# A change to a kernel

A Trainium2 kernel in raw Bass. Each change is traced through the code before it is run; then its result is given, and at the end why.

## The inputs

From the reference program:

~~~python
D_MODEL = 2048
BATCH = 1
SEQ = 256
DEPTH = 2
DEC_BATCH = 8
DEC_SEQ = 8
PAST_LEN = 2048
PAGE_SIZE = 128
N_MIXERS = 2
N_POOL_LAYERS = (DEPTH + 1) // 2
N_MLSTM_LAYERS = DEPTH // 2
POOL_WINDOWS = (2, 4, 8, 16)
N_POOL_GROUPS = len(POOL_WINDOWS)
POOL_GROUP_DIM = D_MODEL // N_POOL_GROUPS
POOL_BUF = max(POOL_WINDOWS) - 1
MLSTM_HEADS = 4
QK_DIM = D_MODEL // 2
V_DIM = D_MODEL
QK_HEAD_DIM = QK_DIM // MLSTM_HEADS
V_HEAD_DIM = V_DIM // MLSTM_HEADS
MLSTM_IN_DIM = 2 * QK_DIM + 2 * V_DIM + 2 * MLSTM_HEADS
CHUNK = 64
GATE_CAP = 15.0
D_FF = 4 * D_MODEL
EPS = 1e-6
kernel_name = "hybrid_pool_mlstm_decoder_step"
_drawn_inputs = setup_inputs
def setup_inputs(seed: int = 0) -> dict:
    key = jax.random.key(seed)
    ks = jax.random.split(key, 20)
    nrm = jax.random.normal
    f32 = jnp.float32
    b_i = 0.1 * nrm(ks[10], (N_MLSTM_LAYERS, MLSTM_HEADS), f32)
    b_f = jnp.linspace(3.0, 6.0, MLSTM_HEADS, dtype=f32)[None, :] + 0.1 * nrm(ks[11], (N_MLSTM_LAYERS, MLSTM_HEADS), f32)
    return {
        "x_prompt": nrm(ks[0], (BATCH, SEQ, D_MODEL), f32),
        "x_sample": nrm(ks[1], (DEC_BATCH, DEC_SEQ, D_MODEL), f32),
        "state_pool": nrm(ks[2], (N_POOL_LAYERS, DEC_BATCH, POOL_BUF, D_MODEL), f32),
        "state_mlstm_C": 0.05 * nrm(ks[3], (N_MLSTM_LAYERS, DEC_BATCH, MLSTM_HEADS, QK_HEAD_DIM, V_HEAD_DIM), f32),
        "state_mlstm_n": 0.1 * nrm(ks[4], (N_MLSTM_LAYERS, DEC_BATCH, MLSTM_HEADS, QK_HEAD_DIM), f32),
        "state_mlstm_m": nrm(ks[5], (N_MLSTM_LAYERS, DEC_BATCH, MLSTM_HEADS), f32),
        "norm_mix": 1.0 + 0.02 * nrm(ks[6], (DEPTH, D_MODEL), f32),
        "norm_ffn": 1.0 + 0.02 * nrm(ks[7], (DEPTH, D_MODEL), f32),
        "norm_final": 1.0 + 0.02 * nrm(ks[8], (D_MODEL,), f32),
        "pool_w": nrm(ks[9], (N_POOL_LAYERS, N_POOL_GROUPS, POOL_GROUP_DIM, POOL_GROUP_DIM), f32) * POOL_GROUP_DIM ** -0.5,
        "pool_scale": 1.0 + 0.02 * nrm(ks[12], (N_POOL_LAYERS, D_MODEL), f32),
        "mlstm_w_in": nrm(ks[13], (N_MLSTM_LAYERS, D_MODEL, MLSTM_IN_DIM), f32) * D_MODEL ** -0.5,
        "mlstm_b_gate": jnp.concatenate([b_i, b_f], axis=-1),
        "mlstm_head_norm": 1.0 + 0.02 * nrm(ks[14], (N_MLSTM_LAYERS, V_DIM), f32),
        "mlstm_w_out": nrm(ks[15], (N_MLSTM_LAYERS, V_DIM, D_MODEL), f32) * V_DIM ** -0.5,
        "ffn_w_up": nrm(ks[16], (DEPTH, D_MODEL, D_FF), f32) * D_MODEL ** -0.5,
        "ffn_w_down": nrm(ks[17], (DEPTH, D_FF, D_MODEL), f32) * D_FF ** -0.5,
    }
def setup_inputs(seed=0):
    import zlib
    import numpy as np
    out = dict(_drawn_inputs(seed))
    spreads = {}
    factors = {}
    for name, (base, spread) in spreads.items():
        noise = np.random.default_rng([zlib.crc32(name.encode()), seed]).standard_normal(out[name].shape)
        drawn = base * np.exp(spread * noise) if base else spread * noise
        out[name] = __import__('jax').numpy.asarray(drawn.astype(out[name].dtype))
    for name, factor in factors.items():
        out[name] = (out[name] * factor).astype(out[name].dtype)
    return out
~~~

## The kernel

This version passes the check below. Parts that the changes do not touch are left out, as marked.

~~~python
from contextlib import ExitStack
import numpy as np
import concourse.bass as bass
from concourse import mybir
F32 = mybir.dt.float32
F32R = mybir.dt.float32r
ACT = mybir.ActivationFunctionType
ALU = mybir.AluOpType
P = 128
D = 2048
KT = D // P
TP, NSEQ, TS = 256, 8, 8
NS = NSEQ * TS
T = TP + NS
TT = 3
ROWS = (P, P, NS)
EPS = 1e-6
RING = 4
CK = 2
NC = 512
MT = NC // P
CH = KT // CK
LEAD = 3
GROUPS = 4
PAD = 15
B0, B1, BS, BP = 0, P + 16, 2 * P + 16, 2 * P + 16 + NS
B_ALL = BP + NS
# ... lines 28 to 32 left out
D_FF = 4 * D
SLICES = D_FF // D
# ... lines 35 to 38 left out
def chunk_no(s, c):
    return s * CH + (2 * GROUPS + c)
def used(s, c):
    return s * (CH + MT - 1) + (5 * GROUPS + (c + 1 if c < CH - 1 else CH + MT - 1))
def tile_done(s, m):
    return s * (CH + MT - 1) + (5 * GROUPS + CH + m)
# ... lines 45 to 54 left out
def tiles_out(s, m):
    return s * MT + (MT * GROUPS + m + 1)
def fill_list():
    prep = lambda h: [("turn", h, t) for t in range(TT)] + [("rows", h, 0), ("score", h, 0)]
# ... lines 59 to 80 left out
def bc(ap, shape):
    return ap.unsqueeze(1).broadcast_to(shape)
def build(nc, A, O):
    with ExitStack() as ctx:
# ... lines 85 to 89 left out
        def sem(name):
            return ctx.enter_context(nc.semaphore(name))
        hT = sb("hT", [P, KT, T])
        w_raw = sb("w_raw", [P, RING, CK, NC])
        w_hi = sb("w_hi", [P, RING, CK, NC], F32R)
        w_lo = sb("w_lo", [P, RING, CK, NC], F32R)
        ident = sb("ident", [P, P])
# ... lines 97 to 99 left out
        seqmask = sb("seqmask", [P, TT, 1 + NSEQ])
# ... lines 101 to 107 left out
        xcol = sb("xcol", [P, 4])
        rcol = sb("rcol", [P, 4])
# ... lines 110 to 112 left out
        with ExitStack() as r:
            xrow = sb("xrow", [P, TT, D], F32, r)
            gain = sb("gain", [P, D], F32, r)
# ... lines 116 to 123 left out
        with ExitStack() as r:
            band = sb("band", [P, GROUPS, B_ALL], F32, r)
            srow = sb("srow", [P, D], F32, r)
            junk = sb("junk", [P, D], F32, r)
            u = sb("u", [P, TT, D], F32, r)
        with ExitStack() as r:
# ... lines 130 to 133 left out
            with ExitStack() as r2:
                scan_p = [head_rows(f"scan_p{i}", [P + TP], r2) for i in range(2)]
                scan_s = [head_rows(f"scan_s{i}", [NSEQ, 4 + TS], r2) for i in range(2)]
# ... lines 137 to 144 left out
            yrow = sb("yrow", [P, TT, D], F32, r)
        with ExitStack() as r:
# ... lines 147 to 158 left out
            qwm = sb("qwm", [P, 2, NSEQ * (NS + TS)], F32, r)
# ... lines 160 to 162 left out
            nrow = gates_n[0:1 + NSEQ, 0:HEADS * DK]
            gates = gates_n[GP:GP + HEADS, :]
            cols = sb("cols", [P, 6, HEADS], F32, r)
            dect = sb("dect", [1 + NSEQ, HEADS], F32, r)
        rden, r2b, hss = (rv, rden_odd), sqt, acc
# ... lines 168 to 175 stand in the diff
        c_in = [sem(f"c_in{i}") for i in range(3)]
        c_out = [sem(f"c_out{i}") for i in range(3)]
        pool_out = sem("pool_out")
        outs = sem("outs")
        y_out = sem("y_out")
        consts = sem("consts")
        w_hi_ok = sem("w_hi_ok")
        w_lo_ok = sem("w_lo_ok")
        gemm = sem("gemm")
        evicted = sem("evicted")
# ... lines 186 to 192 stand in the diff
        dve = sem("dve_chain")
        pool_c = sem("pool_chain")
        act_c = sem("act_chain")
        vec_turned = sem("vec_turned")
# ... lines 197 to 248 left out
        w_up = [A["ffn_w_up"][i].rearrange("(c t p) n -> c p t n", t=CK, p=P) for i in range(2)]
        w_down = [A["ffn_w_down"][i].rearrange("(s c t p) n -> s c p t n", c=CH, t=CK, p=P) for i in range(2)]
        w_qkvo = A["mlstm_w_in"][0].rearrange("(c t p) n -> c p t n", t=CK, p=P)
        w_out = A["mlstm_w_out"][0].rearrange("(c t p) n -> c p t n", t=CK, p=P)
        w_pool = A["pool_w"][0].rearrange("g (c t p) n -> g c p t n", t=CK, p=P)
        w_gate = A["mlstm_w_in"][0].rearrange("(k p) n -> p k n", p=P)[:, :, 2 * HEADS * DK + 2 * D:]
        c_dram = A["state_mlstm_C"][0].rearrange("b h (t p) n -> b h p t n", p=P)
# ... lines 256 to 259 left out
        def tok(t):
            return slice(t * P, t * P + ROWS[t])
# ... lines 262 to 269 left out
        def seqs(row, a=0):
            return row[:, a + TP:a + T].rearrange("h (b t) -> h b t", t=TS)
        def scan(eng, link, op):
            for n in range(8):
                w, a, b = 1 << n, scan_p[n % 2], scan_p[1 - n % 2]
                link(eng.tensor_tensor(b[:, P:], a[:, P:], a[:, P - w:P + TP - w], op))
            for n in range(3):
                w, a, b = 1 << n, scan_s[n % 2], scan_s[1 - n % 2]
                link(eng.tensor_tensor(b[:, :, 4:], a[:, :, 4:], a[:, :, 4 - w:4 + TS - w], op))
# ... lines 279 to 289 stand in the diff
                src = src.rearrange("(k p) -> k p", p=P) if len(src.shape) == 1 else src.rearrange("l (k p) -> (l k) p", p=P)
                sp.dma_start(vrow[at:at + src.shape[0], :], src).then_inc(vecs_in, 16)
            def load(s, c, src):
                sp.wait_ge(w_lo_ok, chunk_no(s, c) - RING + 1)
                sp.dma_start(w_raw[:, c % RING], src).then_inc(w_in[c % RING], 16)
            def state_load(h, b):
                if b > 1:
                    sp.wait_ge(c_out[c_slot(b)], 16 * (c_stores(h, b) - 1))
                elif h:
                    sp.wait_ge(c_out[c_slot(b)], 16 * c_stores(h - 1, b + 6))
                sp.dma_start(cst[:, c_slot(b)], c_dram[b, h]).then_inc(c_in[c_slot(b)], 16)
            def state_store(h, b):
                if b == "prompt":
                    sp.wait_ge(drained, FILL["updp", h, 0])
                    sp.wait_ge(drained_a, ACT_FILL["updp", h, 0])
                    sp.dma_start(c_new_p[h], cst[:, 0]).then_inc(c_out[0], 16)
                else:
                    sp.wait_ge(drained, FILL["upd", h, b])
                    sp.dma_start(c_new[b, h], cst[:, c_slot(b)]).then_inc(c_out[c_slot(b)], 16)
            for g in range(GROUPS):
                for c in range(2):
                    n = 2 * g + c
                    if n >= RING:
                        sp.wait_ge(w_lo_ok, n - RING + 1)
                    sp.dma_start(w_raw[:, n % RING], w_pool[g, c]).then_inc(w_in[n % RING], 16)
                if g == 2:
                    sp.wait_ge(u_ok, TT * GROUPS)
                    sp.dma_start(O["pool_prompt"][0, 0], u[P - PAD:P, 1, :]).then_inc(pool_out, 16)
                    for b in range(NSEQ):
                        sp.dma_start(O["pool_sample"][0, b, PAD - TS:, :], u[b * TS:(b + 1) * TS, 2, :]).then_inc(pool_out, 16)
                    sp.dma_start(O["pool_sample"][0, :, 0:PAD - TS, :], A["state_pool"][0, :, TS:PAD, :]).then_inc(pool_out, 16)
            def ffn(layer, s0):
                with sp.Fori(0, SLICES) as sl:
                    with sp.Fori(0, MT) as j:
                        for c in range(CH):
                            load(s0 + sl * 8 + j, c, w_up[layer][c][:, :, bass.ds(sl * D + j * NC, NC)])
                    with sp.Fori(0, MT) as j:
                        for c in range(CH):
                            load(s0 + 4 + sl * 8 + j, c, w_down[layer][sl, c][:, :, bass.ds(j * NC, NC)])
            ffn(0, S_FFN0)
            with sp.Fori(0, 8) as j:
                for c in range(CH):
                    load(S_QKV + j, c, w_qkvo[c][:, :, bass.ds(j * NC, NC)])
            sp.wait_ge(op_lo_ok, 2 * KT)
            sp.wait_ge(a_lo_ok, SLICES * KT)
            for b in range(2):
                state_load(0, b)
            for q in range(HEADS + 1):
                for c in range(CH):
                    if q < HEADS:
                        load(S_O + q, c, w_qkvo[c][:, :, (8 + q) * NC:(9 + q) * NC])
                    else:
                        load(S_OUT, c, w_out[c][:, :, 0:NC])
# ... lines 343 to 352 left out
            with sp.Fori(1, MT) as j:
                for c in range(CH):
                    load(S_OUT + j, c, w_out[c][:, :, bass.ds(j * NC, NC)])
            ffn(1, S_FFN1)
            for n, halves in enumerate(zip(ACT_HALVES, DVE_HALVES)):
                for done, (t, half) in zip((y_done_a, y_done_d), halves):
                    sp.wait_ge(done, n + 1)
                    y = O["y_prompt"][0, t * P:(t + 1) * P, :] if t < 2 else O["y_sample"].rearrange("b t d -> (b t) d")
                    cut = slice(half * D // 2, (half + 1) * D // 2)
                    sp.dma_start(y[:, cut], yrow[0:ROWS[t], t, cut]).then_inc(y_out, 16)
            for i in range(3):
                sp.wait_ge(c_out[i], 16 * 3 * HEADS)
            sp.wait_ge(pool_out, 16 * (2 + NSEQ))
            sp.wait_ge(outs, 16 * 4)
            sp.wait_ge(y_out, 16 * 2 * TT)
        @block.gpsimd
        def _(pool):
            n_chain = [0]
            def link(ins):
                n_chain[0] += 1
                ins.then_inc(pool_c, 1)
                pool.wait_ge(pool_c, n_chain[0])
            def select(ap, pattern, cm, base=0, op=ALU.is_ge, fill=0.0):
                link(pool.affine_select(out=ap, in_=ap, compare_op=op, fill=fill, base=base, pattern=pattern,
                                        channel_multiplier=cm))
            link(pool.memset(xcol[:, :], 1.0))
            link(pool.memset(ident[:, :], 0.0))
            pool.affine_select(out=ident[:, :], in_=ident[:, :], compare_op=ALU.not_equal, fill=1.0, base=0,
# ... lines 381 to 406 stand in the diff
            link(pool.memset(causal_s[:, :], 0.0))
            select(causal_s[:, :], [[1, NS]], -1, fill=NEG)
            select(causal_s[:, :].rearrange("p (b t) -> p b t", t=TS), [[-TS, NSEQ], [0, TS]], 1, fill=NEG)
            link(pool.memset(seqmask[:, :, :], 0.0))
            link(pool.memset(seqmask[:, 0:2, 0:1], 1.0))
            link(pool.memset(seqmask[:, 2, 1:], 1.0))
            for at in (0, NS):
                select(seqmask[at:at + NS, 2, 1:], [[-TS, NSEQ]], 1)
                select(seqmask[at:at + NS, 2, 1:], [[TS, NSEQ]], -1, base=TS - 1)
            link(pool.memset(sel[:, :, :], 0.0))
            select(sel[:, :, :], [[-1, HEADS], [0, P]], 1, op=ALU.not_equal, fill=1.0)
            with nc.allow_non_contiguous_dma("a few values"):
                pool.dma_start(bgate[:, :], A["mlstm_b_gate"][0].rearrange("(g h) -> h g", h=HEADS)).then_inc(small_in, 16)
                pool.dma_start(m0[:, :], A["state_mlstm_m"][0].rearrange("b h -> h b")).then_inc(small_in, 16)
            def squares(j, base, tiles=KT):
                if j:
                    pool.wait_ge(r_inv, 2 * j)
                link(pool.memset(acc[:, :], 0.0))
                for k in range(tiles):
                    pool.wait_ge(evicted, base + k + 1)
                    pool.tensor_tensor(sqt[:, :], hT[:, k, :], hT[:, k, :], ALU.mult).then_inc(sq_ok, 1)
                    pool.wait_ge(sq_ok, KT * j + k + 1)
                    pool.tensor_tensor(acc[:, :], acc[:, :], sqt[:, :], ALU.add).then_inc(ssq_ok, 1)
# ... lines 430 to 436 left out
            def hidden_tiles(first, s, k0):
                for m in range(MT):
# ... lines 439 to 441 left out
                    pool.tensor_tensor(sq[:, m % 2], relu[:, m], relu[:, m], ALU.mult).then_inc(a_sq_ok, 1)
                    pool.wait_ge(a_sq_ok, first + m + 1)
                    pool.wait_ge(a_hi_ok, first + m + 1)
                    pool.tensor_tensor(lo, sq[:, m % 2:m % 2 + 1], hi.bitcast(F32), ALU.subtract).then_inc(a_lo_ok, 1)
# ... lines 446 to 454 left out
            for n, at in enumerate((GP, 64)):
                pool.tensor_tensor(gw_lo[:, :, at:at + HEADS], gw_raw[:, :, n * HEADS:(n + 1) * HEADS],
                                   gw_hi[:, :, at:at + HEADS].bitcast(F32), ALU.subtract).then_inc(gw_lo_ok, 1)
            squares(1, MT * GROUPS + MT * (S_QKV - MT))
# ... lines 459 to 462 left out
            pool.dma_start(nrow[1:, :], A["state_mlstm_n"][0].rearrange("b h d -> b (h d)")).then_inc(small_in, 16)
            pool.wait_ge(tanh_ok, 4)
            scan(pool, link, ALU.add)
            link(pool.tensor_copy(nbrow[:, 0:TP], scan_p[0][:, P:]))
            link(pool.tensor_copy(seqs(nbrow), scan_s[1][:, :, 4:]))
            link(pool.tensor_scalar(grow[:, :], grow[:, :], CAP, None, ALU.mult))
            link(pool.tensor_tensor(grow[:, :], grow[:, :], nbrow[:, :], ALU.add))
# ... lines 470 to 475 left out
            m0b = m0[:, :].unsqueeze(2).broadcast_to([HEADS, NSEQ, TS])
            last_s = seqs(mrow)[:, :, TS - 1]
            last_p = mrow[:, TP - 1:TP]
            link(pool.memset(gates[:, R_DEC:R_WK], 0.0))
            link(pool.tensor_scalar(gates[:, R_NEGM:R_E], mrow[:, :], -1.0, None, ALU.mult))
            link(pool.tensor_tensor(gates[:, R_E:R_WI], nbrow[:, :], mrow[:, :], ALU.subtract))
            link(pool.tensor_tensor(gates[:, R_WI:R_DEC].rearrange("h (b t) -> h b t", t=TS), m0b, seqs(mrow), ALU.subtract))
            link(pool.tensor_scalar(gates[:, R_DEC:R_DEC + 1], last_p, -1.0, None, ALU.mult))
            link(pool.tensor_tensor(gates[:, R_DEC + 1:R_DEC + 1 + NSEQ], m0[:, :], last_s, ALU.subtract))
            link(pool.tensor_tensor(gates[:, R_WK:R_WK + TP], grow[:, 0:TP], last_p.broadcast_to([HEADS, TP]), ALU.subtract))
            link(pool.tensor_tensor(seqs(gates, R_WK), seqs(grow),
                                    last_s.unsqueeze(2).broadcast_to([HEADS, NSEQ, TS]), ALU.subtract))
            link(pool.tensor_tensor(mnew[:, 0:1], last_p, nbrow[:, TP - 1:TP], ALU.subtract))
            link(pool.tensor_tensor(mnew[:, 1:], last_s, seqs(nbrow)[:, :, TS - 1], ALU.subtract))
# ... lines 490 to 495 left out
            def weigh_keys(h):
                pool.wait_ge(drained, FILL["turn", h, 2])
                kp, ks = kvp[:, :, DV:], kvs[:, h % 2, DV:]
                pool.tensor_tensor(kp, kp, cols[:, 1:4:2, h].unsqueeze(2).broadcast_to([P, 2, DK]),
                                   ALU.mult).then_inc(kw_ok, 1)
                pool.tensor_scalar(ks, ks, cols[:, 5, h:h + 1], None, ALU.mult).then_inc(kw_ok, 1)
            def head_squares(h):
                pool.wait_ge(att_s, h + 1)
                s4 = qkv[:, sq_block(h):sq_block(h) + 4, :]
                link(pool.tensor_tensor(s4, att(h), att(h), ALU.mult))
                link(pool.tensor_tensor(s4[:, 0:2], s4[:, 0:2], s4[:, 2:4], ALU.add))
                if h:
                    pool.wait_ge(x3_filled, X3_USES[f"ms{h - 1}"])
                pool.tensor_tensor(hss[:, :], s4[:, 0], s4[:, 1], ALU.add).then_inc(hss_ok, 1)
# ... lines 510 to 522 left out
            squares(2, MT * GROUPS + MT * S_OUT)
            ffn(1, S_FFN1)
            squares(3, MT * GROUPS + MT * (S_END - MT), KT - MT)
        @block.scalar
        def _(act):
# ... lines 528 to 536 left out
            def slab(s, after=None, mid=None, last=False):
# ... lines 538 to 541 left out
                    elif not last:
                        split(s + 1, c - CH)
                    if mid and i in mid:
                        mid[i]()
                for m in range(MT):
# ... lines 547 to 553 stand in the diff
                act.wait_ge(consts, 1)
                if t:
                    act.wait_ge(x_sq, t)
                act.activation(junk[0:ROWS[t], :], xrow[0:ROWS[t], t, :], ACT.Square,
# ... lines 558 to 568 stand in the diff
                act.activation(op_hi[:, k, :], hT[:, k, :], ACT.Copy, scale=scale).then_inc(op_hi_ok, 1)
            def d_hi(g):
                for i in range(MT):
                    act.wait_ge(d_ok, MT * g + i + 1)
                    act.activation(a_hi[:, MT * g + i, :], X[i][:, 0:T], ACT.Copy).then_inc(d_hi_ok, 1)
# ... lines 574 to 576 left out
            act.wait_ge(u_ok, TT * GROUPS)
            for g in range(GROUPS):
                for n in (2 * g + LEAD, 2 * g + LEAD + 1):
                    split_pool(n) if n < 8 else split(0, n - 8)
                if g + 2 < GROUPS:
# ... lines 582 to 595 left out
            def ffn(layer, s0, rj):
                f0 = KT * SLICES * layer
                slab(s0, hidden(s0, f0, 0), {6: lambda: root(rj, Rb[:, :], rv[:, :])})
# ... lines 599 to 611 left out
            for j in range(MT):
                s = S_QKV - MT + j
                slab(s, norm_op(s, 1, V_MIX + KT))
                if j == 0:
                    act.wait_ge(small_in, 48)
                    act.wait_ge(gw_lo_ok, 2)
                    for n, at in enumerate((GP, 64)):
                        act.activation(gw_hi[:, :, at:at + HEADS], gw_raw[:, :, n * HEADS:(n + 1) * HEADS],
                                       ACT.Copy).then_inc(gw_hi_ok, 1)
            slab(S_QKV, None, {6: lambda: root(2, Rb[:, :], rv[:, :])})
# ... lines 622 to 628 left out
            act.activation(scan_s[0][:, :, 4:], gz[:, 1, TP:].rearrange("h (b t) -> h b t", t=TS), ACT.Ln,
# ... lines 630 to 634 left out
            def prep(h, i):
                p = h % 2
                if i < TT:
# ... lines 638 to 640 left out
                elif i == TT:
# ... lines 642 to 646 left out
            slab(S_QKV + 7, None, {i + 1: (lambda i=i: prep(0, i)) for i in range(TT + 1)})
            def root2(h):
                act.wait_ge(r2_inv, h + 1)
                act.activation(r2b[:, :], r2b[:, :], ACT.Sqrt).then_inc(r2_ok, 1)
# ... lines 651 to 658 left out
            for h in range(HEADS):
# ... lines 660 to 665 left out
                for c in range(CH):
# ... lines 667 to 675 left out
                    if h + 1 < HEADS and 1 <= c <= TT + 1:
# ... lines 677 to 704 left out
            def keep(j):
                act.wait_ge(y_turned, j + 1)
                act.activation(yrow[:, 0, j * NC:(j + 1) * NC], X[0][:, :], ACT.Copy).then_inc(y_kept_a, 1)
                act.activation(yrow[0:NS, 2, j * NC:(j + 1) * NC], X[2][0:NS, :], ACT.Copy).then_inc(y_kept_a, 1)
            def end_square(m):
                act.wait_ge(evicted, tiles_out(S_END - 1, m))
                act.activation(relu[:, m, :], hT[:, KT - MT + m, :], ACT.Square).then_inc(sq_end, 1)
            act.wait_ge(a_lo_ok, 2 * SLICES * KT)
            for j in range(MT):
                slab(S_END - MT + j, end_square if j == MT - 1 else None, {2: lambda: keep(j - 1)} if j else None,
# ... lines 715 to 721 stand in the diff
                y = yrow[0:ROWS[t], t, half * D // 2:(half + 1) * D // 2]
                act.activation(y, y, ACT.Copy, scale=rcol[0:ROWS[t], t:t + 1]).then_inc(y_done_a, 1)
        @block.vector
        def _(v):
            n_chain = [0]
            def link(ins):
                n_chain[0] += 1
                ins.then_inc(dve, 1)
                v.wait_ge(dve, n_chain[0])
            def lo_of(slot):
                v.tensor_tensor(w_lo[:, slot], w_raw[:, slot], w_hi[:, slot].bitcast(F32), ALU.subtract).then_inc(w_lo_ok, 1)
# ... lines 733 to 738 left out
            def slab(s, evict, mid=None, last=False):
# ... lines 740 to 745 left out
                    if mid and i in mid:
                        mid[i]()
                for m in range(MT):
                    v.wait_ge(gemm, tile_done(s, m))
# ... lines 750 to 763 stand in the diff
                    v.wait_ge(d_hi_ok, k + 1)
                    v.tensor_tensor(a_lo[:, k, :], X[i][:, 0:T], a_hi[:, k, :].bitcast(F32), ALU.subtract).then_inc(d_lo_ok, 1)
            def op_split(j, k, col):
                v.wait_ge(op_hi_ok, KT * j + k + 1)
# ... lines 768 to 777 stand in the diff
            normalised(1)
            split_pool(0)
            d_lo(0)
            normalised(2)
# ... lines 782 to 785 left out
            for g in range(GROUPS):
                for n in (2 * g + LEAD, 2 * g + LEAD + 1):
                    split_pool(n) if n < 8 else split(0, n - 8)
                for m in range(MT):
                    k = MT * g + m
                    v.wait_ge(gemm, pool_tile(g, m))
                    v.scalar_tensor_tensor(out=hT[:, k, :], in0=G[:, m, 0:T], scalar=vec(V_SCALE + k), in1=hT[:, k, :],
                                           op0=ALU.mult, op1=ALU.add).then_inc(evicted, 1)
                if g + 2 < GROUPS:
# ... lines 795 to 798 left out
            def hidden(s, first):
                def evict(m):
# ... lines 801 to 803 left out
                    v.scalar_tensor_tensor(out=relu[:, m], in0=G[:, m, 0:T], scalar=0.0, in1=Rb[:, :], op0=ALU.max,
                                           op1=ALU.mult).then_inc(evicted, 1)
                return evict
            def add(k0):
                def evict(m):
                    h = hT[:, bass.ds(k0 + m, 1), :]
                    v.tensor_tensor(h, G[:, m:m + 1, 0:T], h, ALU.add).then_inc(evicted, 1)
                return evict
            def add_norm(s, j, col):
                k0 = (s % 4) * MT
                def evict(m):
                    h = hT[:, k0 + m, :]
                    v.tensor_tensor(h, G[:, m, 0:T], h, ALU.add).then_inc(evicted, 1)
# ... lines 817 to 820 left out
                return evict
            def ffn(layer, s0, rj):
                f0 = KT * SLICES * layer
                def norm():
# ... lines 825 to 831 stand in the diff
                with v.Fori(0, MT) as j:
                    slab(s0 + 4 + j, add(j * MT))
                with v.Fori(1, SLICES - 1) as sl:
                    with v.Fori(0, MT) as j:
                        slab(s0 + sl * 8 + j, hidden(s0 + sl * 8 + j, f0 + sl * KT + j * MT))
                    with v.Fori(0, MT) as j:
                        slab(s0 + 4 + sl * 8 + j, add(j * MT))
# ... lines 839 to 845 left out
            def proj(pos):
                def evict(m):
                    v.tensor_tensor(qkv[:, bass.ds(pos(m), 1), :], G[:, m:m + 1, 0:T], bc(Rb[:, :], [P, 1, T]),
                                    ALU.mult).then_inc(evicted, 1)
# ... lines 850 to 852 left out
            def norm():
                v.wait_ge(r_sum, 2)
                inverse(2, rv[:, :], X[3][:, 0:T], D)
            def gate_rows():
# ... lines 857 to 863 stand in the diff
            slab(S_QKV + 1, proj(q_pos(1)))
            with v.Fori(0, 2) as j:
                slab(S_QKV + 2 + j, proj(k_pos(j)))
            v.wait_ge(g_ok, 1)
            scan(v, link, ALU.max)
            v.tensor_scalar(mrow[:, 0:TP], scan_p[0][:, P:], 0.0, None, ALU.max).then_inc(m_ok, 1)
            v.tensor_tensor(seqs(mrow), scan_s[1][:, :, 4:], m0[:, :].unsqueeze(2).broadcast_to([HEADS, NSEQ, TS]),
# ... lines 871 to 878 left out
            def prep(h, i):
                p = h % 2
                if i < TT:
# ... lines 882 to 884 left out
                elif i == TT:
# ... lines 886 to 889 left out
                    v.scalar_tensor_tensor(out=eb[:, 0:P], in0=negm[:, 0:P], scalar=cols[:, 0, h:h + 1], in1=causal[:, :],
                                           op0=ALU.add, op1=ALU.add)
                    v.tensor_scalar(eb[:, P:TP], negm[:, P:TP], cols[:, 0, h:h + 1], None, ALU.add)
                    v.scalar_tensor_tensor(out=eb[:, TP:384], in0=negm[:, P:TP], scalar=cols[:, 2, h:h + 1],
                                           in1=causal[:, :], op0=ALU.add, op1=ALU.add)
                    v.scalar_tensor_tensor(out=eb[0:NS, 384:448], in0=negm[0:NS, TP:T], scalar=cols[0:NS, 4, h:h + 1],
                                           in1=causal_s[0:NS, :], op0=ALU.add, op1=ALU.add).then_inc(drained, 1)
                else:
                    v.wait_ge(filled, FILL["score", h, 0])
                    v.wait_ge(eb_exp, 2 * h + 2)
                    v.scalar_tensor_tensor(out=ST[:, 0:384], in0=X[0][:, 0:384], scalar=QSCALE, in1=eb[:, 0:384],
                                           op0=ALU.mult, op1=ALU.mult)
                    v.scalar_tensor_tensor(out=ST[0:NS, 384:448], in0=X[0][0:NS, 384:448], scalar=QSCALE,
                                           in1=eb[0:NS, 384:448], op0=ALU.mult, op1=ALU.mult)
                    v.tensor_copy(nts[:, :], X[1][:, 0:18]).then_inc(drained, 1)
                    v.wait_ge(drained_a, ACT_FILL["rows", h, 0])
                    for t in range(2):
                        ins = v.scalar_tensor_tensor(out=qw[:, t, :], in0=qkv[:, head_block(h) + t, TP:T], scalar=QSCALE,
                                                     in1=EW[:, p, T:T + NS], op0=ALU.mult, op1=ALU.mult)
                    link(ins)
                    v.wait_ge(drained, FILL["score", h, 0])
                    for t in range(2):
                        ins = v.tensor_tensor(qn[:, t, :].rearrange("p (b t) -> p b t", t=TS),
                                              qw[:, t, :].rearrange("p (b t) -> p b t", t=TS),
                                              nts[:, 9 * t + 1:9 * t + 9].unsqueeze(2).broadcast_to([P, NSEQ, TS]), ALU.mult)
                    ins.then_inc(prep_ok, 1)
            slab(S_QKV + 7, proj(lambda m: KT + 12 + m),
                 {0: token_gates, **{i + 1: (lambda i=i: prep(0, i)) for i in range(TT + 2)}})
            def mean_square(h):
                v.wait_ge(x3_filled, X3_USES[f"ms{h}"])
                v.tensor_scalar(r2b[:, :], X[3][:, 0:T], 1.0 / DV, EPS, ALU.mult, ALU.add).then_inc(x3_read, 1)
                v.wait_ge(x3_read, X3_USES[f"ms{h}"])
                v.reciprocal(r2b[:, :], r2b[:, :]).then_inc(r2_inv, 1)
            def gated(h):
# ... lines 924 to 926 left out
                for i in range(4):
                    ins = v.scalar_tensor_tensor(out=att(h)[:, i], in0=att(h)[:, i], scalar=vec(V_HEAD + 4 * h + i),
                                                 in1=r2b[:, :], op0=ALU.mult, op1=ALU.mult)
                link(ins)
                v.tensor_tensor(att(h), att(h), z4, ALU.mult).then_inc(att_ok, 1)
            def a_lo_of(k):
                v.wait_ge(att_hi_ok, k + 1)
                v.tensor_tensor(a_lo[:, k, :], qkv[:, KT + k, :], a_hi[:, k, :].bitcast(F32), ALU.subtract).then_inc(att_lo_ok, 1)
            def samples_out(h):
                v.wait_ge(x2_turned, h + 1)
                v.tensor_tensor(att(h)[:, :, TP:T], X[2][:, 0:4 * NS].rearrange("p (a t) -> p a t", t=NS),
                                bc(rden[h % 2][:, TP:T], [P, 4, NS]), ALU.mult).then_inc(att_s, 1)
            def key_lo(h, b):
                v.wait_ge(kwb_hi_ok, NSEQ * h + b + 1)
                half = slice(NS, 2 * NS)
                v.scalar_tensor_tensor(out=kwb[half, b % 2, :], in0=kvs[half, h % 2, DV:],
                                       scalar=seqmask[half, 2, 1 + b:2 + b], in1=kwb[half, b % 2, :].bitcast(F32),
                                       op0=ALU.mult, op1=ALU.subtract).then_inc(kwb_ok, 1)
            for h in range(HEADS):
# ... lines 946 to 949 left out
                link(v.scalar_tensor_tensor(out=rd[:, :], in0=X[3][:, 0:T], scalar=-1.0, in1=EW[:, p, 0:T],
                                            op0=ALU.mult, op1=ALU.max))
                v.tensor_tensor(rd[:, :], X[3][:, 0:T], rd[:, :], ALU.max).then_inc(x3_read, 1)
                v.wait_ge(x3_read, X3_USES[f"den{h}"])
                link(v.reciprocal(rd[:, :], rd[:, :]))
                v.wait_ge(filled, FILL["num", h, 0])
                for i in range(2):
                    ins = v.tensor_tensor(att(h)[:, 2 * i:2 * i + 2, 0:TP], X[i][:, :].rearrange("p (a t) -> p a t", t=TP),
                                          bc(rd[:, 0:TP], [P, 2, TP]), ALU.mult)
# ... lines 959 to 961 left out
                for t in range(2):
                    ins = v.tensor_copy(qwm[:, t, :].rearrange("p (b r) -> p b r", r=NS + TS)[:, :, 0:TS],
                                        qw[:, t, :].rearrange("p (b t) -> p b t", t=TS))
                ins.then_inc(qwm_ok, 1)
                v.wait_ge(v_hi_ok, h + 1)
                v.tensor_tensor(v_lo[:, :], kvs[:, p, 0:DV], v_hi[:, :].bitcast(F32), ALU.subtract).then_inc(v_lo_ok, 1)
# ... lines 968 to 972 left out
                v.scalar_tensor_tensor(out=nh, in0=nh, scalar=dect[:, h:h + 1], in1=X[3][0:1 + NSEQ, 0:DK],
                                       op0=ALU.mult, op1=ALU.add).then_inc(x3_read, 1)
                for c in range(CH):
# ... lines 976 to 984 left out
                    if h + 1 < HEADS and 1 <= c <= TT + 2:
# ... lines 986 to 993 left out
                    if c == CH - 1:
                        for m in range(MT):
                            v.wait_ge(gemm, tile_done(S_O + h, m))
                            v.tensor_tensor(qkv[:, z_block(h) + m, :], G[:, m, 0:T], Rb[:, :], ALU.mult).then_inc(evicted, 1)
                    v.wait_ge(filled, FILL["upd", h, c])
                    for t in range(2):
                        st = cst[:, c_slot(c), t, :]
                        ins = v.scalar_tensor_tensor(out=st, in0=st, scalar=EW[:, p, T + NS + 1 + c:T + NS + 2 + c],
                                                     in1=X[t][:, :], op0=ALU.mult, op1=ALU.add)
# ... lines 1003 to 1019 left out
            def keep(j):
                v.wait_ge(y_turned, j + 1)
                v.tensor_copy(yrow[:, 1, j * NC:(j + 1) * NC], X[1][:, :]).then_inc(y_kept_d, 1)
            for j in range(MT):
                def evict(m, j=j):
                    k = j * MT + m
                    h = hT[:, k, :]
                    v.tensor_tensor(h, G[:, m, 0:T], h, ALU.add).then_inc(evicted, 1)
                    v.wait_ge(evicted, tiles_out(S_END - MT + j, m))
                    v.tensor_scalar(yT[:, k, :], h, vec(V_FIN + k), None, ALU.mult).then_inc(y_ok, 1)
                slab(S_END - MT + j, evict, {2: lambda: keep(j - 1)} if j else None, last=j == MT - 1)
# ... lines 1031 to 1040 stand in the diff
                y = yrow[0:ROWS[t], t, half * D // 2:(half + 1) * D // 2]
                v.tensor_scalar(y, y, rcol[0:ROWS[t], t:t + 1], None, ALU.mult).then_inc(y_done_d, 1)
        @block.tensor
        def _(pe):
            def turn(out, in_, rows=P):
                if in_.shape[-1] == P:
                    return pe.transpose(out, in_, ident[0:rows, 0:rows])
                return pe.matmul(out, in_, ident[0:rows, 0:rows], start=True, stop=True, skip_group_check=True)
            def chunk(slot, hi, lo, k0, first, last, tile=None, ready=None):
                for m in range(MT):
                    if tile:
                        tile(m)
                    for t in range(CK):
# ... lines 1054 to 1056 left out
                        w = slice(m * P, (m + 1) * P)
# ... lines 1058 to 1065 left out
            def slab(s, hi, lo, ready=None, mid=None):
                for c in range(CH):
                    pe.wait_ge(w_lo_ok, chunk_no(s, c) + 1)
                    free = (lambda m: pe.wait_ge(evicted, s * MT + (MT * (GROUPS - 1) + m + 1))) if c == 0 else None
# ... lines 1070 to 1073 left out
            for t in range(TT):
                pe.wait_ge(x_in[t], 16)
                for q in range(GROUPS):
                    n = GROUPS * t + q
                    if n >= MT:
                        pe.wait_ge(x_kept, n - MT + 1)
                    for i in range(MT):
                        k = MT * q + i
                        ins = pe.transpose(G[:, n % MT, i * ROWS[t]:(i + 1) * ROWS[t]], xrow[0:ROWS[t], t, k * P:(k + 1) * P],
                                           ident[0:ROWS[t], 0:ROWS[t]])
                    ins.then_inc(x_turned, 1)
            pe.wait_ge(vecs_in, 16 * 5)
# ... lines 1086 to 1091 stand in the diff
                        pe.wait_ge(d_lo_ok, MT * (g - 1) + i + 1)
                    pe.matmul(X[i][:, 0:P + 16], u[:, 0, f], band[:, g, B0:B1], start=True, stop=False, skip_group_check=True)
                    pe.matmul(X[i][:, P:TP], u[:, 1, f], band[:, g, B1:BS], start=False, stop=False, skip_group_check=True)
# ... lines 1095 to 1102 stand in the diff
                if g + 1 < GROUPS:
                    differences(g + 1)
                pe.wait_ge(d_lo_ok, MT * (g + 1))
                for c in range(2):
                    n = 2 * g + c
                    pe.wait_ge(w_lo_ok, n + 1)
                    if n == 0:
                        pe.wait_ge(x_kept, TT * GROUPS)
# ... lines 1111 to 1156 left out
            def token_gates():
                pe.wait_ge(gates_exp, 1)
                pe.wait_ge(gz_ok, 3)
                eye = ident[GP:GP + HEADS, GP:GP + HEADS]
                for t in range(TT):
                    for n, row in enumerate((grow[:, tok(t)], gates[:, R_WK + t * P:R_WK + t * P + ROWS[t]])):
                        at = 4 * (2 * t + n)
                        for r in range(0, P, ROWS[t]):
                            pe.matmul(X[0][r:r + ROWS[t], at:at + HEADS], row, eye, start=at == 0, stop=True,
# ... lines 1166 to 1168 left out
            def prep(h, i):
                q = head_block(h)
                if i < TT:
                    bank_free(("turn", h, i))
                    pe.wait_ge(evicted, tiles_out(S_QKV + (7 if h else 4), MT - 1))
                    for r in range(0, P, ROWS[i]):
                        for n in range(4):
                            turn(X[0][r:r + ROWS[i], n * P:(n + 1) * P], qkv[:, KT + 4 * h + n, tok(i)])
                        for n in range(2):
                            ins = turn(X[1][r:r + ROWS[i], n * P:(n + 1) * P], qkv[:, q + 2 + n, tok(i)])
                elif i == TT:
# ... lines 1180 to 1182 left out
                else:
                    bank_free(("score", h, 0))
                    first = True
                    for rows, a, b, at in ((P, 0, TP, 0), (P, P, TP, TP), (NS, TP, T, 384)):
                        for t in range(2):
                            pe.matmul(X[0][0:rows, at:at + b - a], qkv[:, q + 2 + t, a:a + rows], qkv[:, q + t, a:b],
# ... lines 1189 to 1191 left out
                    for t in range(2):
                        ins = pe.matmul(X[1][:, 9 * t:9 * t + 9], nrow[:, h * DK + t * P:h * DK + (t + 1) * P],
                                        ident[0:9, 0:9], start=t == 0, stop=True, skip_group_check=True)
                ins.then_inc(filled, 1)
            slab(S_QKV + 7, op_hi, op_lo, None, lambda c: token_gates() if c == 0 else prep(0, c - 1) if c <= TT + 2 else None)
# ... lines 1197 to 1206 left out
            for h in range(HEADS):
# ... lines 1208 to 1218 left out
                for n in range(4):
                    w = slice(n * P, (n + 1) * P)
                    at = (n % 2) * TP
                    pe.matmul(X[n // 2][:, at:at + TP], kvp[:, 0, w], ST[:, 0:TP], start=n % 2 == 0, stop=False,
                              skip_group_check=True)
                    ins = pe.matmul(X[n // 2][:, at + P:at + TP], kvp[:, 1, w], ST[:, TP:384], start=False, stop=True,
# ... lines 1225 to 1230 left out
                for t in range(TT):
                    ins = pe.matmul(X[3][0:1 + NSEQ, 0:DK], seqmask[0:ROWS[t], t, :],
                                    kvp[:, t, DV:] if t < 2 else kvs[0:NS, p, DV:], start=t == 0, stop=t == TT - 1)
                ins.then_inc(x3_filled, 1)
                for c in range(CH):
# ... lines 1236 to 1252 left out
                    if h + 1 < HEADS and 1 <= c <= TT + 2:
# ... lines 1254 to 1273 left out
            def y_back(j):
# ... lines 1275 to 1278 left out
                for t in range(TT):
                    for m in range(MT):
                        ins = turn(X[t][0:ROWS[t], m * P:(m + 1) * P], yT[:, j * MT + m, tok(t)])
                ins.then_inc(y_turned, 1)
            def token_sums(x, first, last):
                for t in range(TT):
                    ins = pe.matmul(X[3][0:ROWS[t], t:t + 1], x[:, tok(t)], ones[:, 0:1], start=first and t == 0, stop=last,
# ... lines 1286 to 1297 left out
_INS = ["x_prompt", "x_sample", "state_pool", "state_mlstm_C", "state_mlstm_n", "state_mlstm_m", "norm_mix",
        "norm_ffn", "norm_final", "pool_w", "pool_scale", "mlstm_w_in", "mlstm_b_gate", "mlstm_head_norm",
        "mlstm_w_out", "ffn_w_up", "ffn_w_down"]
_OUTS = [("y_prompt", (1, TP, D)), ("y_sample", (NSEQ, TS, D)), ("pool_prompt", (1, 1, PAD, D)),
# ... lines 1302 to 1308 left out
    arrays, ins, outs = {}, {}, {}
# ... lines 1310 to 1312 left out
        ins[name] = nc.dram_tensor(f"in_{name}", a.shape, F32, kind="ExternalInput").ap()
# ... lines 1314 to 1318 left out
~~~

## The check

Each version is built for the chip and then run in the instruction-level simulator with its race detector on. The run must end, and the outputs must be finite and agree with the reference within bounds. A version can fail by a data race, a semaphore race, a deadlock, NaN or inf, wrong values, a read of memory that it has not written, or a refusal by the build. The simulator fills memory that was never written with NaN and refuses most reads of bytes that still belong to an earlier tile. The race detector takes semaphore waits and drains, with what follows from them, as order. Queue order serves between TensorE's matmuls and transposes, except in the row-tile case below; on another engine it does not order a compute instruction's write after an earlier compute instruction's read, whatever the distance. It also counts as data races, when nothing orders them, two engines on one PSUM bank and 32-partition quadrant, reads included; two matmuls from different row tiles of one tiling mode into one bank and quadrant; and two Pool instructions in which different Q7 cores both read or both write the same 16 partitions, the cores being counted from each operand's start partition. A wait on an engine's compute instruction covers its earlier compute instructions. Most reads of SBUF or PSUM bytes last written under another tensor's name are refused, padding included.

## Change 1, to the kernel above

~~~diff
--- before.py
+++ after.py
@@ -168,8 +168,8 @@
         G = ctx.enter_context(nc.psum_tensor("G", [P, MT, 512], F32))
         X = [ctx.enter_context(nc.psum_tensor(f"X{i}", [P, 512], F32)) for i in range(4)]
         x_in = [sem(f"x_in{t}") for t in range(TT)]
-        state_in = sem("state_in")
-        gain_in = sem("gain_in")
+        state_in = [sem(f"state_in{i}") for i in range(2)]
+        gain_in = [sem(f"gain_in{i}") for i in range(2)]
         vecs_in = sem("vecs_in")
         small_in = sem("small_in")
         w_in = [sem(f"w_in{i}") for i in range(RING)]
@@ -186,7 +186,10 @@
         x_sq = sem("x_sq")
         x_turned = sem("x_turned")
         x_kept = sem("x_kept")
-        bands_ok = sem("bands_ok")
+        band_drawn = sem("band_drawn")
+        band_ok = sem("band_ok")
+        r0_inv = sem("r0_inv")
+        r0_ok = sem("r0_ok")
         r_sum = sem("r_sum")
         r_inv = sem("r_inv")
         r_ok = sem("r_ok")
@@ -279,11 +282,16 @@
         block = ctx.enter_context(nc.Block())
         @block.sync
         def _(sp):
+            state = A["state_pool"][0].rearrange("b r d -> (b r) d")
+            parts = (slice(0, NC), slice(NC, D))
             for t in range(TT):
                 src = A["x_prompt"][0, t * P:(t + 1) * P, :] if t < 2 else A["x_sample"].rearrange("b t d -> (b t) d")
+                if t == 2:
+                    sp.dma_start(gain[:, parts[0]], A["norm_mix"][0:1, parts[0]].broadcast_to([P, NC])).then_inc(gain_in[0], 16)
                 sp.dma_start(xrow[0:ROWS[t], t, :], src).then_inc(x_in[t], 16)
-            sp.dma_start(gain[:, :], A["norm_mix"][0:1, :].broadcast_to([P, D])).then_inc(gain_in, 16)
-            sp.dma_start(srow[0:NSEQ * PAD, :], A["state_pool"][0].rearrange("b r d -> (b r) d")).then_inc(state_in, 16)
+            sp.dma_start(srow[0:NSEQ * PAD, parts[0]], state[:, parts[0]]).then_inc(state_in[0], 16)
+            sp.dma_start(gain[:, parts[1]], A["norm_mix"][0:1, parts[1]].broadcast_to([P, D - NC])).then_inc(gain_in[1], 16)
+            sp.dma_start(srow[0:NSEQ * PAD, parts[1]], state[:, parts[1]]).then_inc(state_in[1], 16)
             for name, at in (("norm_mix", V_MIX), ("norm_ffn", V_FFN), ("norm_final", V_FIN),
                              ("pool_scale", V_SCALE), ("mlstm_head_norm", V_HEAD)):
                 src = A[name]
@@ -381,26 +389,20 @@
                                pattern=[[-1, P]], channel_multiplier=1).then_inc(consts, 1)
             pool.wait_ge(consts, 1)
             for g in range(GROUPS):
-                link(pool.memset(band[:, g, :], 1.0 / (2 << g)))
-            for n in range(PAD):
-                link(pool.memset(band[:, GROUPS - 1, n:n + 1], 1.0 / (n + 1)))
-            for g in range(GROUPS - 1):
                 w = 2 << g
-                link(pool.tensor_copy(band[:, g, 0:w - 1], band[:, GROUPS - 1, 0:w - 1]))
-            for at, n in ((B0, P + 16), (B1, P), (BS, NS)):
-                select(band[:, :, at:at + n], [[0, GROUPS], [1, n]], -1)
-                for g in range(GROUPS if n > NS else 2):
-                    select(band[:, g, at:at + n], [[-1, n]], 1, base=(2 << g) - 1)
-            same = band[:, :, BS:BS + NS].rearrange("p g (b t) -> p g b t", t=TS)
-            for g in range(GROUPS):
-                select(same[:, g], [[-TS, NSEQ], [0, TS]], 1)
+                link(pool.memset(band[:, g, :], 1.0 / w))
+                for n in range(w - 1):
+                    link(pool.memset(band[:, g, n:n + 1], 1.0 / (n + 1)))
+                for at, n in ((B0, P + 16), (B1, P), (BS, NS)):
+                    select(band[:, g, at:at + n], [[1, n]], -1)
+                    if w < TS or n > NS:
+                        select(band[:, g, at:at + n], [[-1, n]], 1, base=w - 1)
+                same = band[:, g, BS:BS + NS].rearrange("p (b t) -> p b t", t=TS)
+                select(same, [[-TS, NSEQ], [0, TS]], 1)
                 past = band[:, g, BP:BP + NS].rearrange("p (b t) -> p b t", t=TS)
-                select(past, [[-PAD, NSEQ], [-1, TS]], 1, base=(2 << g) - 16)
-                select(past, [[PAD, NSEQ], [0, TS]], -1, base=PAD - 1)
-            for at, n in ((B0, P), (B1, P), (BS, NS)):
-                ins = pool.tensor_tensor(band[:, :, at:at + n], band[:, :, at:at + n], bc(ident[:, 0:n], [P, GROUPS, n]),
-                                         ALU.subtract)
-            ins.then_inc(bands_ok, 1)
+                select(past, [[-PAD, NSEQ], [-1, TS]], 1, base=w - 16)
+                pool.affine_select(out=past, in_=past, compare_op=ALU.is_ge, fill=0.0, base=PAD - 1,
+                                   pattern=[[PAD, NSEQ], [0, TS]], channel_multiplier=-1).then_inc(band_drawn, 1)
             link(pool.memset(ones[:, :], 1.0))
             link(pool.memset(causal[:, :], 0.0))
             select(causal[:, :], [[1, P]], -1, fill=NEG)
@@ -547,7 +549,7 @@
                     if after:
                         after(m)
             def root(j, dst, src):
-                act.wait_ge(r_inv, 2 * j + 2)
+                act.wait_ge(r_inv, 2 * j)
                 act.activation(dst, src, ACT.Sqrt).then_inc(r_ok, 1)
             for t in range(TT):
                 act.wait_ge(x_in[t], 16)
@@ -558,11 +560,14 @@
                                accum_out=xcol[0:ROWS[t], t:t + 1]).then_inc(x_sq, 1)
                 for q in range(GROUPS):
                     n = GROUPS * t + q
+                    if q == 1:
+                        act.wait_ge(r0_inv, 2 * t + 2)
+                        r = rcol[0:ROWS[t], t:t + 1]
+                        act.activation(r, r, ACT.Sqrt).then_inc(r0_ok, 1)
                     act.wait_ge(x_turned, n + 1)
                     act.activation(hT[:, MT * q:MT * q + MT, tok(t)],
                                    G[:, n % MT, 0:MT * ROWS[t]].rearrange("p (a r) -> p a r", r=ROWS[t]),
                                    ACT.Copy).then_inc(x_kept, 1)
-            root(0, rcol[:, 0:TT], rcol[:, 0:TT])
             split_pool(0)
             split_pool(1)
             def op_split(j, k, scale):
@@ -715,7 +720,7 @@
                      last=j == MT - 1)
             keep(MT - 1)
             root(4, rcol[:, 0:TT], rcol[:, 0:TT])
-            act.wait_ge(r_ok, 5)
+            act.wait_ge(r_ok, 4)
             act.wait_ge(y_kept_a, 2 * MT)
             act.wait_ge(y_kept_d, MT)
             for t, half in ACT_HALVES:
@@ -750,14 +755,31 @@
                     evict(m)
             def inverse(j, dst, src, n):
                 v.tensor_scalar(dst, src, 1.0 / n, EPS, ALU.mult, ALU.add).then_inc(r_inv, 1)
-                v.wait_ge(r_inv, 2 * j + 1)
+                v.wait_ge(r_inv, 2 * j - 1)
                 v.reciprocal(dst, dst).then_inc(r_inv, 1)
+            def tile_inverse(t):
+                v.wait_ge(x_sq, t + 1)
+                r = rcol[0:ROWS[t], t:t + 1]
+                v.tensor_scalar(r, xcol[0:ROWS[t], t:t + 1], 1.0 / D, EPS, ALU.mult, ALU.add).then_inc(r0_inv, 1)
+                v.wait_ge(r0_inv, 2 * t + 1)
+                v.reciprocal(r, r).then_inc(r0_inv, 1)
+            def less_token(g):
+                v.wait_ge(band_drawn, g + 1)
+                for at, n in ((B0, P), (B1, P), (BS, NS)):
+                    ins = v.tensor_tensor(band[:, g, at:at + n], band[:, g, at:at + n], ident[:, 0:n], ALU.subtract)
+                ins.then_inc(band_ok, 1)
             def normalised(g):
                 cols_g = slice(g * NC, (g + 1) * NC)
+                v.wait_ge(gain_in[1 if g else 0], 16)
                 for t in range(TT):
                     rows = slice(0, ROWS[t])
+                    if g == 0:
+                        tile_inverse(t)
+                        v.wait_ge(r0_ok, t + 1)
                     v.scalar_tensor_tensor(out=u[rows, t, cols_g], in0=xrow[rows, t, cols_g], scalar=rcol[rows, t:t + 1],
                                            in1=gain[rows, cols_g], op0=ALU.mult, op1=ALU.mult).then_inc(u_ok, 1)
+                if g:
+                    less_token(g)
             def d_lo(g):
                 for i in range(MT):
                     k = MT * g + i
@@ -768,10 +790,7 @@
                 v.scalar_tensor_tensor(out=op_lo[:, k, :], in0=hT[:, k, :], scalar=vec(col + k),
                                        in1=op_hi[:, k, :].bitcast(F32), op0=ALU.mult, op1=ALU.subtract).then_inc(op_lo_ok, 1)
             v.wait_ge(consts, 1)
-            v.wait_ge(x_sq, TT)
-            inverse(0, rcol[:, 0:TT], xcol[:, 0:TT], D)
-            v.wait_ge(gain_in, 16)
-            v.wait_ge(r_ok, 1)
+            less_token(0)
             normalised(0)
             v.wait_ge(vec_turned, 1)
             v.tensor_copy(vecs[:, :], X[3][:, T:T + V_ALL]).then_inc(vecs_ok, 1)
@@ -825,7 +844,7 @@
                     v.wait_ge(r_sum, rj)
                     inverse(rj, rv[:, :], X[3][:, 0:T], D)
                 def ready():
-                    v.wait_ge(r_ok, rj + 1)
+                    v.wait_ge(r_ok, rj)
                 slab(s0, hidden(s0, f0), {5: norm, 7: ready})
                 with v.Fori(1, MT) as j:
                     slab(s0 + j, hidden(s0 + j, f0 + j * MT))
@@ -857,7 +876,7 @@
                 v.wait_ge(small_in, 32)
                 v.tensor_scalar(bgate[:, :], bgate[:, :], 1.0 / CAP, None, ALU.mult).then_inc(gz_ok, 1)
                 v.wait_ge(gates_sum, 1)
-                v.wait_ge(r_ok, 3)
+                v.wait_ge(r_ok, 2)
                 v.tensor_tensor(gz[:, 0, :], X[0][GP:GP + HEADS, 0:T], Rb[GP:GP + HEADS, :], ALU.mult).then_inc(gz_ok, 1)
                 v.tensor_tensor(gz[:, 1, :], X[0][64:64 + HEADS, 0:T], Rb[64:64 + HEADS, :], ALU.mult).then_inc(gz_ok, 1)
             slab(S_QKV, proj(q_pos(0)), {5: norm, 7: gate_rows})
@@ -1031,10 +1050,10 @@
             v.wait_ge(r_sum, 4)
             v.tensor_scalar(rcol[:, 0:2], X[3][:, 0:2], 1.0 / D, EPS, ALU.mult, ALU.add)
             v.tensor_scalar(rcol[0:NS, 2:3], X[3][0:NS, 2:3], 1.0 / D, EPS, ALU.mult, ALU.add).then_inc(r_inv, 1)
-            v.wait_ge(r_inv, 9)
+            v.wait_ge(r_inv, 7)
             v.reciprocal(rcol[:, 0:TT], rcol[:, 0:TT]).then_inc(r_inv, 1)
             keep(MT - 1)
-            v.wait_ge(r_ok, 5)
+            v.wait_ge(r_ok, 4)
             v.wait_ge(y_kept_a, 2 * MT)
             v.wait_ge(y_kept_d, MT)
             for t, half in DVE_HALVES:
@@ -1086,6 +1105,8 @@
             pe.transpose(X[3][:, T:T + V_ALL], vrow[0:V_ALL, :], ident[0:V_ALL, 0:V_ALL]).then_inc(vec_turned, 1)
             def differences(g):
                 pe.wait_ge(u_ok, TT * (g + 1))
+                pe.wait_ge(band_ok, g + 1)
+                pe.wait_ge(state_in[1 if g else 0], 16)
                 for i in range(MT):
                     f = slice((MT * g + i) * P, (MT * g + i + 1) * P)
                     if g:
@@ -1095,8 +1116,6 @@
                     pe.matmul(X[i][:, TP:T], u[0:NS, 2, f], band[0:NS, g, BS:BP], start=False, stop=False, skip_group_check=True)
                     pe.matmul(X[i][:, TP:T], srow[0:NSEQ * PAD, f], band[0:NSEQ * PAD, g, BP:B_ALL], start=False, stop=True,
                               skip_group_check=True).then_inc(d_ok, 1)
-            pe.wait_ge(bands_ok, 1)
-            pe.wait_ge(state_in, 16)
             pe.wait_ge(vecs_ok, 1)
             differences(0)
             for g in range(GROUPS):
~~~

### Trace

1. The hunks in order.
- Semaphores: `state_in` and `gain_in` become pairs. `bands_ok` goes, and `band_drawn`, `band_ok`, `r0_inv` and `r0_ok` come.
- Sync: the `gain` and `srow` loads are split into columns 0:512 and 512:2048, and the first gain part is moved before the t=2 `xrow` load.
- Pool: `band` is built per group, and the identity subtraction is dropped there.
- Scalar: `root` waits for `2 * j`, a per-tile Sqrt of `rcol` is added at q == 1, and `root(0, ...)` is removed. The last `r_ok` wait becomes 4.
- Vector: `inverse` is renumbered, and `tile_inverse` and `less_token` are added. `normalised` changes, and the whole-tile `inverse(0, ...)` is removed. The `ready`, `gate_rows` and tail constants drop (r_ok by 1, r_inv by 2).
- Tensor: `differences` waits for `band_ok` and `state_in`, and the global waits are removed.

2. Loads. `gain[:, parts[0]]` takes a source broadcast to [128, 512], and the second takes one to [128, 1536], so the shapes agree. Each of the four DMAs has its own semaphore, so 16 on one means its whole transfer has landed. The Trainium skill's DMA page asks for the full 16. Group 0 uses columns 0:512 and waits on index 0. Groups 1 to 3 lie in 512:2048 and wait on index 1. For `srow`, `f` with g=0 ends at 512. Both close.

3. Does the Pool still draw the same band? For w=2 the memset gives 1/2, then column 0 becomes 1. For w=16 columns 0 to 14 become 1/1 to 1/15, as before. The second select ran for BS only when g < 2, and `w < TS` holds for w=2 and w=4 only, which is the same. `same` and `past` have the same bases, w - 1 and w - 16. Each step is linked, and the last select increments `band_drawn`. It follows linked writes, so the values close.

4. `less_token(g)` waits for `band_drawn` at g + 1 and subtracts ident on [0,128), [144,272) and [272,336), which are disjoint. ident is covered by `v.wait_ge(consts, 1)`. `band_ok` rises on the third subtraction, whose completion covers the earlier two. PE waits for `band_ok, g + 1`: 1 for g=0, 4 for g=3. Pool writes to group g+1 touch other bytes. No race appears.

5. Can the per-tile root form a cycle? Trip t=0: Scalar squares tile 0 (x_sq 1), copies q=0 and waits for r0_inv 2. Vector waits for x_sq 1, writes r0_inv 1, waits for 1 and reciprocates to 2. Scalar takes the Sqrt and gives r0_ok 1, which Vector waits for. Trip t=2: x_sq 3, r0_inv 5 then 6, r0_ok 3. PE needs `x_kept` and `x_in`, while Vector first needs `consts`, `band_drawn` 1 and gain part 0, none of which waits on Scalar. No cycle. The Sqrt reads what a waited reciprocal wrote, and the Vector reads after r0_ok. Each t has its own column.

6. `r_inv` recount. inverse(1) raises it to 1 and waits for 2*1-1 = 1, then reaches 2; root(1) waits for 2. inverse(2) waits for 3 and reaches 4; root(2) waits for 4. With the ffn of layer 1 at rj 3, 5 and 6 follow. The tail gives 7, waits for 7, reaches 8, and root(4) waits for 8. The numbers agree.

7. `r_ok` recount: roots 1, 2, 3, 4 give 1, 2, 3, 4. `ready` waits for rj, `gate_rows` waits for 2, and both tails wait for 4. These match.

8. The unchanged Pool line `pool.wait_ge(r_inv, 2 * j)` in `squares` now means that inverse(j) is done, a stronger condition than before. squares(1) needs 2, from inverse(1) in the first ffn slab; that depends on squares(0), which has already been issued. squares(2) needs 4, from inverse(2) in slab S_QKV, fed by squares(1). squares(3) needs 6, from inverse(3), fed by squares(2). No cycle. Any `r_inv` or `r_ok` wait in the omitted lines cannot be counted.

9. Which bytes of `rcol` are written now? The removed line `inverse(0, rcol[:, 0:TT], xcol[:, 0:TT], D)` wrote all 128 partitions of columns 0 to 2. Its source was complete because of `pool.memset(xcol[:, :], 1.0)`. The new code writes `r = rcol[0:ROWS[t], t:t + 1]`. For t=0 and t=1 that is 128 rows. For t=2, `ROWS[2]` is NS = 64, so only partitions 0:64 of column 2 are written. The Scalar Sqrt covers the same 64.

10. Does anything read `rcol[64:128, 2]`? `normalised` reads `rcol[rows, t:t + 1]` with 64 rows at t=2, so it does not. The tail does: `v.tensor_scalar(rcol[:, 0:2], ...)` fills columns 0 and 1, and `v.tensor_scalar(rcol[0:NS, 2:3], X[3][0:NS, 2:3], ...)` fills only 0:64 of column 2. Then `v.reciprocal(rcol[:, 0:TT], rcol[:, 0:TT])` reads all 128 partitions of columns 0:3, including partitions 64 to 127 of column 2.

11. Is there another writer of those 64 values? The Pool's opening memsets name `xcol` and `ident`, not `rcol`. `rcol` is allocated under its own name, `sb("rcol", [P, 4])`, in the outer scope, so another tensor's bytes do not serve either. No printed line writes them. A memset in an omitted line cannot be excluded, but the only visible full write was the one this diff removes.

12. What follows downstream? The reciprocal takes never-written bytes, filled with NaN in the simulator, and root(4) on `rcol[:, 0:TT]` takes its result. The final scaling of y uses `rcol[0:ROWS[t], t:t + 1]`, 64 rows at t=2, so the stored outputs would not carry it. The fault is the read itself, certain on every schedule.

13. Ranking. Loads, bands, the root handshake and the renumbering all close. The remaining fault is at the tail: a full-partition reciprocal over a column whose upper half has lost its only visible writer. The forecast is a refused read of unwritten memory, with NaN on the way as its other face.

Verdict before the run: it reads memory that it has not written, or goes out of bounds (chance of passing: 8 in 100).

### Result

The version read memory that it had not written, or went out of bounds.

~~~text
RuntimeError: Attempt to read data for sbuf tensor rcol (id: 23) accessed memory that's partially uninitialized
~~~

## Trying a fix

Step 10 already found this. The message's rcol is the tensor of the tail's `v.reciprocal(rcol[:, 0:TT], rcol[:, 0:TT])`; partitions 64 to 127 of column 2 are the uninitialized part. One early full write, ordered by `consts`, also covers `root(4, ...)` and keeps the per-tile roots.

~~~diff
--- before.py
+++ after.py
@@ -384,4 +384,5 @@
                 link(pool.affine_select(out=ap, in_=ap, compare_op=op, fill=fill, base=base, pattern=pattern,
                                         channel_multiplier=cm))
+            pool.memset(rcol[:, :], 1.0)
             link(pool.memset(xcol[:, :], 1.0))
             link(pool.memset(ident[:, :], 0.0))
~~~

The memset gives every partition of `rcol` the value 1.0, and the idle half of column 2 stays 1.0 through the tail's reciprocal and Sqrt. Scalar and Vector both wait for `consts` before touching `rcol`, and that wait covers the earlier Pool memset. No semaphore count or allocation changes. The read came near the end, so most of the changed handshakes have probably run; a race hidden by the abort, or wrong values, remains the risk. Chance of passing: 87 in 100.

The patched version passed the check.

The pass confirms that the unwritten half of column 2 was the only fault the check could find, and that the recounted waits hold there; the patched version was not run on a chip. The added memset gives the tail's read written bytes and keeps the whole change, at the price of one more Pool instruction before the bands. By the code it changes no stored output, since the 64 idle values never reach one, so it only quiets the check. Cutting the tail's reciprocal and `root(4, ...)` to the live rows would be another place to mend.

## Why change 1 failed

The deciding rule, that a Vector instruction may not read memory never written even where the result is unused, comes from the check. Before the change, `inverse(0, rcol[:, 0:TT], xcol[:, 0:TT], D)` wrote every partition of the three columns, and `pool.memset(xcol[:, :], 1.0)` had given it a full-height source.

On a chip (not run) only the checker objects: by the code the lanes are independent per partition, and the y scaling uses `rcol[0:ROWS[t], t:t + 1]`, 64 rows at t=2.

The trace in hindsight. The deciding work is steps 9 to 11, and they hold: the old full-height write, the new write of live rows only, and the tail reciprocal with no printed writer of the remaining rows before it. Recounted, the numbers hold: `r0_inv` reaches 2, 4 and 6, `r_inv` ends at 8 and `r_ok` at 4. Step 3 is wrong in one detail: the select on `same` has base 0, w - 1 is the base of the window select before it, and `past` has the bases w - 16 and PAD - 1. These are the old bases, so its conclusion stands. Step 11 rested on left-out lines, allowing for an unseen memset of `rcol`; the message settles that none covered all the bytes read. Step 8 left possible unseen `r_inv` or `r_ok` waits uncounted. The failed run alone does not settle them, but the patched version, which differs only in one memset, passed and so settles them for the simulator.

To carry over. When a full-height write is split into per-tile writes of only the live rows, look for every later instruction that still takes the buffer at full height, even far down the kernel, and name who writes the remaining partitions.
